# Placement, column interleaving and read direction of the split weight granules for the first input projection, the query projection and their neighbours

A Trainium2 kernel in Tile, reviewed for correctness before it was run.

## The reference

~~~python
import math
import jax, jax.numpy as jnp
from jax import lax
import numpy as np
D_MODEL = 2048
BATCH = 1
SEQ = 512
DEPTH = 1
MLA_HEADS = 16
QK_NOPE_DIM = 128
QK_ROPE_DIM = 64
V_HEAD_DIM = 128
Q_LORA_RANK = 768
KV_LORA_RANK = 512
ROPE_THETA = 10000.0
Q_BLOCK = 128
MLA_WIDTH = MLA_HEADS * V_HEAD_DIM
SGU_GROUPS = 16
SGU_CHUNK = 128
SGU_WIDTH = D_MODEL
SGU_GROUP_DIM = SGU_WIDTH // SGU_GROUPS
NORM_EPS = 1e-6
IN_SPLITS = (Q_LORA_RANK, KV_LORA_RANK, QK_ROPE_DIM, MLA_WIDTH,
             SGU_WIDTH, SGU_WIDTH, SGU_WIDTH, D_MODEL, D_MODEL)
IN_WIDTH = sum(IN_SPLITS)
kernel_name = "hybrid_mla_sgu_gated_block"
def rmsnorm(x, g):
    xf = x.astype(jnp.float32)
    y = xf * lax.rsqrt(jnp.mean(xf * xf, axis=-1, keepdims=True) + NORM_EPS)
    return (y * g.astype(jnp.float32)).astype(x.dtype)
def split_cols(t, sizes):
    idx = list(np.cumsum(sizes)[:-1])
    return jnp.split(t, idx, axis=-1)
def rope_tables(positions, dtype):
    inv_freq = 1.0 / (ROPE_THETA ** (jnp.arange(0, QK_ROPE_DIM, 2, dtype=jnp.float32) / QK_ROPE_DIM))
    ang = positions.astype(jnp.float32)[..., None] * inv_freq
    return jnp.cos(ang).astype(dtype), jnp.sin(ang).astype(dtype)
def apply_rope(t, cos, sin):
    t1, t2 = jnp.split(t, 2, axis=-1)
    return jnp.concatenate([t1 * cos - t2 * sin, t2 * cos + t1 * sin], axis=-1)
def causal_mla_attention(q_nope, q_rope, k_nope, k_rope, v):
    B, S, H, _ = q_nope.shape
    nb = S // Q_BLOCK
    scale = 1.0 / math.sqrt(QK_NOPE_DIM + QK_ROPE_DIM)
    qn = q_nope.reshape(B, nb, Q_BLOCK, H, QK_NOPE_DIM).transpose(1, 0, 2, 3, 4)
    qr = q_rope.reshape(B, nb, Q_BLOCK, H, QK_ROPE_DIM).transpose(1, 0, 2, 3, 4)
    kpos = jnp.arange(S)
    def one_block(args):
        qn_b, qr_b, blk = args
        s = (jnp.einsum('bqhd,bkhd->bhqk', qn_b, k_nope)
             + jnp.einsum('bqhd,bkd->bhqk', qr_b, k_rope))
        s = s.astype(jnp.float32) * scale
        qpos = blk * Q_BLOCK + jnp.arange(Q_BLOCK)
        mask = kpos[None, :] <= qpos[:, None]
        s = jnp.where(mask[None, None], s, -jnp.inf)
        p = jax.nn.softmax(s, axis=-1).astype(v.dtype)
        return jnp.einsum('bhqk,bkhd->bqhd', p, v)
    o = lax.map(one_block, (qn, qr, jnp.arange(nb)))
    return o.transpose(1, 0, 2, 3, 4).reshape(B, S, H * V_HEAD_DIM)
def chunked_causal_sgu(u, v, sgu_norm_g, w_spatial, b_spatial):
    B, S, _ = v.shape
    nc = S // SGU_CHUNK
    v = rmsnorm(v, sgu_norm_g)
    vc = v.reshape(B, nc, SGU_CHUNK, SGU_GROUPS, SGU_GROUP_DIM)
    tril = jnp.tril(jnp.ones((SGU_CHUNK, SGU_CHUNK), dtype=w_spatial.dtype))
    ws = w_spatial * tril[None]
    mixed = jnp.einsum('gts,bnsgd->bntgd', ws, vc) + b_spatial.T[None, None, :, :, None]
    return u * mixed.reshape(B, S, SGU_WIDTH)
def setup_inputs(seed: int = 0) -> dict:
    key = jax.random.key(seed)
    ks = jax.random.split(key, 16)
    L, D = DEPTH, D_MODEL
    f32 = jnp.float32
    def nrm(k, shape, fan_in, mult=1.0):
        return jax.random.normal(k, shape, f32) * (mult * fan_in ** -0.5)
    def gain(k, shape):
        return 1.0 + 0.01 * jax.random.normal(k, shape, f32)
    x = jax.random.normal(ks[0], (BATCH, SEQ, D), f32)
    c = jax.random.normal(ks[1], (BATCH, D), f32)
    positions = jnp.broadcast_to(jnp.arange(SEQ, dtype=jnp.int32)[None], (BATCH, SEQ))
    return {
        "x": x,
        "c": c,
        "positions": positions,
        "attn_norm_g": gain(ks[2], (L, D)),
        "w_ada": nrm(ks[3], (L, D, 3 * D), D, 0.1),
        "b_ada": 0.01 * jax.random.normal(ks[4], (L, 3 * D), f32),
        "w_in": nrm(ks[5], (L, D, IN_WIDTH), D),
        "q_norm_g": gain(ks[6], (L, Q_LORA_RANK)),
        "w_uq": nrm(ks[7], (L, Q_LORA_RANK, MLA_HEADS * (QK_NOPE_DIM + QK_ROPE_DIM)), Q_LORA_RANK),
        "kv_norm_g": gain(ks[8], (L, KV_LORA_RANK)),
        "w_ukv": nrm(ks[9], (L, KV_LORA_RANK, MLA_HEADS * (QK_NOPE_DIM + V_HEAD_DIM)), KV_LORA_RANK),
        "sgu_norm_g": gain(ks[10], (L, SGU_WIDTH)),
        "w_spatial": nrm(ks[11], (L, SGU_GROUPS, SGU_CHUNK, SGU_CHUNK), SGU_CHUNK),
        "b_spatial": 1.0 + 0.02 * jax.random.normal(ks[12], (L, SGU_GROUPS, SGU_CHUNK), f32),
        "w_out": nrm(ks[13], (L, D, D), D),
        "final_norm_g": gain(ks[14], (D,)),
    }
def reference(x, c, positions, attn_norm_g, w_ada, b_ada, w_in, q_norm_g, w_uq, kv_norm_g,
              w_ukv, sgu_norm_g, w_spatial, b_spatial, w_out, final_norm_g):
    B, S, D = x.shape
    cos, sin = rope_tables(positions, x.dtype)
    c_act = jax.nn.silu(c)
    for l in range(DEPTH):
        mod = c_act @ w_ada[l] + b_ada[l]
        shift, scale, gate = jnp.split(mod, 3, axis=-1)
        h = rmsnorm(x, attn_norm_g[l]) * (1.0 + scale[:, None]) + shift[:, None]
        proj = h @ w_in[l]
        q_lat, kv_lat, k_rope, z_mla, u, v, z_sgu, g_mla, g_sgu = split_cols(proj, IN_SPLITS)
        q = (rmsnorm(q_lat, q_norm_g[l]) @ w_uq[l]).reshape(B, S, MLA_HEADS, QK_NOPE_DIM + QK_ROPE_DIM)
        q_nope, q_rope = q[..., :QK_NOPE_DIM], q[..., QK_NOPE_DIM:]
        q_rope = apply_rope(q_rope, cos[:, :, None, :], sin[:, :, None, :])
        kv = (rmsnorm(kv_lat, kv_norm_g[l]) @ w_ukv[l]).reshape(B, S, MLA_HEADS, QK_NOPE_DIM + V_HEAD_DIM)
        k_nope, v_mla = kv[..., :QK_NOPE_DIM], kv[..., QK_NOPE_DIM:]
        k_rope = apply_rope(k_rope, cos, sin)
        y_mla = causal_mla_attention(q_nope, q_rope, k_nope, k_rope, v_mla) * jax.nn.silu(z_mla)
        y_sgu = chunked_causal_sgu(u, v, sgu_norm_g[l], w_spatial[l], b_spatial[l]) * jax.nn.silu(z_sgu)
        merged = jax.nn.sigmoid(g_mla) * y_mla + jax.nn.sigmoid(g_sgu) * y_sgu
        x = x + gate[:, None] * (merged @ w_out[l])
    return rmsnorm(x, final_norm_g)
_drawn_inputs = setup_inputs
def setup_inputs(seed=0):
    import zlib
    import numpy as np
    out = dict(_drawn_inputs(seed))
    spreads = {}
    factors = {'attn_norm_g': 8.0,
     'b_ada': 8.0,
     'q_norm_g': 8.0,
     'w_uq': 8.0,
     'kv_norm_g': 8.0,
     'w_ukv': 8.0,
     'sgu_norm_g': 8.0,
     'w_spatial': 3.948,
     'b_spatial': 8.0,
     'final_norm_g': 5.574}
    for name, (base, spread) in spreads.items():
        noise = np.random.default_rng([zlib.crc32(name.encode()), seed]).standard_normal(out[name].shape)
        drawn = base * np.exp(spread * noise) if base else spread * noise
        out[name] = __import__('jax').numpy.asarray(drawn.astype(out[name].dtype))
    for name, factor in factors.items():
        out[name] = (out[name] * factor).astype(out[name].dtype)
    return out
~~~

## The kernel before

This version passed the check below.

Parts that the change does not touch are left out, as marked.

~~~python
import math
from contextlib import ExitStack
import numpy as np
import concourse.bass as bass
import concourse.tile as tile
from concourse import mybir
from concourse.masks import make_identity
from concourse._compat import with_exitstack
F32 = mybir.dt.float32
F32R = mybir.dt.float32r
BF16 = mybir.dt.bfloat16
I32 = mybir.dt.int32
AF = mybir.ActivationFunctionType
ALU = mybir.AluOpType
AX = mybir.AxisListType
PSUM = bass.MemoryType.PSUM
P = 128
D = 2048
S = 512
KC = D // P
NB = S // P
H = 16
EPS = 1e-6
SCALE = 1.0 / math.sqrt(192.0)
NEG = -1.0e30
GW = 1024
SAME, GATES, VALUES = (0, 16), (16, 0), (48, 0)
PAD = (48, 16)
TYPES = "zgust"
PAIRS = [((t, h), (t, h + 1)) for h in range(0, 14, 2) for t in TYPES]
PAIRS[:0] = [(("g", 14), ("u", 14))]
PAIRS += [((t, 14), (t, 15)) for t in "st"]
VW = {"a": 512, "b": 384, "v": 320}
V0 = {"a": 0, "b": 1024, "v": 1792}
WARM = (32, 48)
CR = 8
DOTS = (3, 3, 4, 5, 5, 6, 7, 8, 9, 9, 10, 11, 11, 12, 12, 13, 13, 14, 14, 15, 16, 16, 16, 16)
FIXED = (0, 0, 0, 0, 2, 2, 2, 2, 2, 4, 4, 4, 6, 6, 8, 8, 10, 10, 12, 12, 14, 16, 16, 16)
SHIFT_AT = (17, 18, 19, 20, 21, 22, 23, 24, 25, 27, 28, 30, 31, 33, 34, 36)
INV_FREQ = np.array([
    0x3f800000, 0x3f3ff911, 0x3f0ff59a, 0x3ed7e89b, 0x3ea1e89b, 0x3e72d423, 0x3e361887, 0x3e088d77,
    0x3dcccccd, 0x3d99940d, 0x3d6655c2, 0x3d2cba15, 0x3d0186e3, 0x3cc2434f, 0x3c91ad39, 0x3c5a7bf2,
    0x3c23d70a, 0x3bf5b9b0, 0x3bb8449c, 0x3b8a2e77, 0x3b4f3e38, 0x3b1b690d, 0x3ae91528, 0x3aaec98e,
    0x3a83126f, 0x3a44948c, 0x3a136a16, 0x39dd1725, 0x39a5cb60, 0x3978a815, 0x393a7753, 0x390bd472,
], dtype=np.uint32).view(np.float32)
C_BADA, C_GX, C_GQ, C_GS, C_INVF, C_SGN = 0, 48, 64, 74, 90, 91
NVEC = 92
class Stream:
    def __init__(self, nc, raws, parts):
        self.nc = nc
        self.raws = raws
        self.his, self.los = ([(pool, tag + e, pad, None) for pool, tag in parts] for e, pad in zip("hl", PAD))
        self.next_raw = self.next_hi = self.next_lo = 0
        self.limit = None
        self.src, self.raw, self.hi, self.hl, self.early = [], {}, {}, {}, set()
        self.n_dma = self.n_cast = self.n_low = 0
        self.before = {}
        self.held, self.look = 0, len(raws)
    def add(self, ap, n, to=None, off=SAME, fetch=None, after=-1, fine=False):
        self.src.append((ap, n, to, off, fetch, after, fine))
        return len(self.src) - 1
    def dma_to(self, i):
        i = min(i, len(self.src) - 1 if self.limit is None else self.limit)
        while self.n_dma <= i:
            k = self.n_dma
            ap, n, _, _, fetch, after, fine = self.src[k]
            if after >= self.n_low or (ap is not None and self.held == len(self.raws)):
                return
            for f in self.before.pop(k, ()):
                f()
            t = None
            if ap is not None:
                pool, tags = self.raws[self.next_raw]
                self.next_raw = (self.next_raw + 1) % len(self.raws)
                self.held += 1
                if isinstance(tags, str):
                    tile_ = pool.tile([P, GW], F32, tag=tags, name=f"{tags}_{k}")
                    for part, c0, c1 in ap if isinstance(ap, list) else [(ap, 0, n)]:
                        self.nc.sync.dma_start(tile_[:, c0:c1], part)
                    t = [tile_[:, :n]]
                else:
                    assert fine
                    w = n // 2
                    t = [pool.tile([P, S], F32, tag=tag, name=f"{tag}_{k}")[:, :w] for tag in tags]
                    for e in range(2):
                        self.nc.sync.dma_start(t[e], ap[:, e * w:(e + 1) * w])
            self.raw[k] = fetch(t) if fetch else t
            self.n_dma += 1
    def more_raws(self, raws):
        self.raws = self.raws[self.next_raw:] + self.raws[:self.next_raw] + raws
        self.next_raw = len(self.raws) - len(raws)
    def tile(self, k, e, which, turn):
        if self.src[k][2] is not None:
            return None
        pool, tag, pad, at = which[turn]
        o = self.src[k][3][e] if at is None else at
        return pool.tile([P, GW + pad], F32R, tag=tag, name=f"{tag}_{k}")[:, o:o + GW]
    def pieces(self, k):
        n, fine = self.src[k][1], self.src[k][6]
        sls = [slice(0, n // 2), slice(n // 2, n)] if fine else [slice(0, n)]
        raw = self.raw[k]
        return [(sl, raw[0][:, sl] if len(raw) == 1 else raw[e]) for e, sl in enumerate(sls)]
    def cast_to(self, i):
        i = min(i, len(self.src) - 1)
        while self.n_cast <= i:
            k = self.n_cast
            self.dma_to(k)
            to = self.src[k][2]
            if to is not None:
                self.hi[k] = to()
            else:
                self.hi[k] = self.tile(k, 0, self.his, self.next_hi), None
                self.next_hi = (self.next_hi + 1) % len(self.his)
            self.n_cast += 1
            for sl, src in self.pieces(k):
                self.nc.scalar.copy(self.hi[k][0][:, sl], src)
    def split_to(self, i):
        i = min(i, len(self.src) - 1)
        while self.n_low <= i:
            k = self.n_low
            self.cast_to(k)
            hi, lo = self.hi.pop(k)
            if lo is None:
                lo = self.tile(k, 1, self.los, self.next_lo)
                self.next_lo = (self.next_lo + 1) % len(self.los)
            for sl, src in self.pieces(k):
                self.nc.vector.tensor_tensor(out=lo[:, sl], in0=src, in1=hi[:, sl].bitcast(F32), op=ALU.subtract)
            self.n_low += 1
            self.held -= self.src[k][0] is not None and k not in self.early
            del self.raw[k]
            self.hl[k] = (hi, lo)
    def get(self, i, ahead=1, cast=None):
        self.split_to(i + ahead)
        if cast is not None:
            self.cast_to(cast)
        self.dma_to(self.n_low - 1 + self.look)
        return self.hl.pop(i)
@with_exitstack
def trunk_layer(ctx, tc, xT, xn, c, vecs, pos, wada, w1, w2, wv, wv3, wv4, wh, wh15, wq, wqr, wk, wvv, wo, wsT, bsp, gfin, out,
                dbg=None):
    nc = tc.nc
    ACT, DVE, PE, DMA = nc.scalar, nc.vector, nc.tensor, nc.sync
    LEFT, RIGHT = "left", "right"
    def tt(out, in0, in1, op):
        DVE.tensor_tensor(out=out, in0=in0, in1=in1, op=op)
    def stt(out, in0, scalar, in1, op0, op1, **kw):
        DVE.scalar_tensor_tensor(out=out, in0=in0, scalar=scalar, in1=in1, op0=op0, op1=op1, **kw)
    def ts(out, in0, s1, s2, op0, op1=None):
        if op1 is None:
            DVE.tensor_scalar(out=out, in0=in0, scalar1=s1, scalar2=None, op0=op0)
        else:
            DVE.tensor_scalar(out=out, in0=in0, scalar1=s1, scalar2=s2, op0=op0, op1=op1)
    def mm3(ps, ah, al, bh, bl, start, stop):
        PE.matmul(ps, ah, bh, start=start, stop=False)
        PE.matmul(ps, ah, bl, start=False, stop=False)
        PE.matmul(ps, al, bh, start=False, stop=stop)
    def hilo(hi, lo, src):
        ACT.copy(hi, src)
        tt(lo, src, hi.bitcast(F32), ALU.subtract)
    def pool(name, side=LEFT, **kw):
        return tc.tile_pool(name=name, bufs=1, side=side, reuse_waits="tile", **kw)
    class Scope:
        def __init__(self, *a, **kw):
            self.g = pool(*a, **kw)
            self.p = self.g.__enter__()
        def close(self):
            self.g.__exit__(None, None, None)
    uid = [0]
    def nt(p, shape, dt, tag, **kw):
        uid[0] += 1
        return p.tile(shape, dt, tag=tag, name=f"{tag}_{uid[0]}", **kw)
    def bcast(src, n):
        return bass.AP(tensor=src.tensor, offset=src.offset, ap=[[0, P], [1, n]])
    ctx.enter_context(tc.manual_schedule())
    cst = ctx.enter_context(pool("cst"))
    wp = ctx.enter_context(pool("w"))
    edge = ctx.enter_context(pool("edge", side=RIGHT))
    nt(edge, [P, 24], F32, "edge")
    latp = Scope("lat", side=RIGHT)
# ... lines 180 to 201 left out
    ssv = nt(cst, [P, NB, 5], F32, "ssv")
    rv = nt(cst, [P, NB], F32, "rv")
    cosT = nt(latp.p, [P, S], F32, "cosT")
    sinT = nt(latp.p, [P, S], F32, "sinT")
    dram = ctx.enter_context(tc.tile_pool(name="dram", bufs=1, space=bass.MemoryType.DRAM))
    def scratch(name, shape):
        return dram.tile(shape, F32, name=name, tag=name)
    gate_row = scratch("gate_row", [KC, P])
    c_row = scratch("c_row", [1, D])
    v_d = scratch("v_d", [NB, P, D])
    kr_d = scratch("kr_d", [NB, P, 64])
    lat_d = [scratch(f"lat_d{i}", [P, S]) for i in range(13)]
    rope_d = scratch("rope_d", [3, P, P])
    latn_d = [scratch(f"latn_d{i}", [P, S]) for i in range(10)]
    out_d = {t: [scratch(f"{t}_d{i}", [8, P, S]) for i in range(2)] for t in "gt"}
    lat = [nt(latp.p, [P, S], F32, f"lat{i}") for i in range(13)]
    def row_sum(hi, lo):
        ps = bank()
        PE.matmul(ps, ones, hi, start=True, stop=False)
        PE.matmul(ps, ones, lo, start=False, stop=True)
        return ps
    def rstd_from(out, ssq, n):
        ACT.activation(out, ssq, AF.Sqrt, bias=eps, scale=1.0 / n)
        DVE.reciprocal(out=out, in_=out)
    g1 = [ws.add(w1[k], GW) for k in range(KC)]
    g2 = [ws.add(w2[k], 640) for k in range(KC)]
    c1 = [None]
    chain = [None] * 4
    wpair = {"a": wv, "b": wv3}
    def onto(t, src):
        nc.gpsimd.dma_start(t, src, accum_op=ALU.add)
    def both(t, src):
        w = t[0].shape[-1]
        for e, half in enumerate(t):
            onto(half, src[:, e * w:(e + 1) * w])
        return t
    def chain_load(i, c, n):
        chain[i] = t = nt(c1[0].p, [P, GW], F32, f"raw{4 + i}")
        DMA.dma_start(t[:, :n], wpair[c][0, i])
        return [t[:, :n]]
    def chain_add(i, src, n):
        return both([chain[i][:, :n]], src)
    gv, last_of = [], {}
    steps = [("v", "", i) for i in range(8)]
    steps += [(kind[0], p, i) for kind in ("a1", "b1", "a5", "a6", "b5", "a2", "a73", "a4") for i in range(4) for p in kind[1:]]
    steps += [("b", p, int(i)) for p, i in "70 30 71 31 60 61 62 63 72 32 20 21 22 23 73 33 40 41 42 43".split()]
    for cc, p, i in steps:
        if cc == "v":
            g = ws.add([(wv4[i], 0, 640), (wh[H - 2, 0, i // 4][:, i % 4 * 256:(i % 4 + 1) * 256], 640, 896)], 896)
        else:
            w, n = wpair[cc], 2 * VW[cc]
            if p in "1573":
                g = ws.add(w[int(p in "73"), i + 4 * (p in "57")], n, fine=True)
            elif p == "6" and cc == "a":
                g = ws.add(None, n, fetch=lambda t, i=i, n=n: [chain[i][:, :n]], fine=True)
            elif p == "6":
                g = ws.add(w[1, i], n, fetch=lambda t, i=i, n=n: (chain_load(i, "b", n), t)[1], after=last_of[i], fine=True)
            else:
                src = w[int(p == "2"), 4 + i]
                g = ws.add(None, n, fetch=lambda t, i=i, src=src, n=n: chain_add(i, src, n), after=last_of[i], fine=True)
            if p in "624":
                last_of[i] = g
        gv.append(g)
    gq, gr, gk, gvv = {}, {}, {}, {}
    def cut(t, n):
        w = n // 2
        return [t[0][:, e * w:(e + 1) * w] if len(t) == 1 else t[e] for e in range(2)]
    def add_raw(i):
        g, n = gv[steps.index(("b", "6", i))], 2 * VW["b"]
        ws.dma_to(g)
        for c, t in zip(cut([chain[i]], n), cut(ws.raw[g], n)):
            tt(c, c, t, ALU.add)
        ws.raw[g] = [chain[i][:, :n]]
        ws.early.add(g)
        ws.held -= 1
    def add_22(c, i):
        g3, g7, n = gv[steps.index((c, "3", i))], gv[steps.index((c, "7", i))], 2 * VW[c]
        ws.dma_to(g3)
        for t, u in zip(cut(ws.raw[g3], n), cut(ws.raw[g7], n)):
            tt(t, t, u, ALU.add)
    ws.limit = gv[-1]
    gr[0] = ws.add(wqr[0], 768)
    gq[0] = ws.add(wq[0], 768)
    gk[0] = ws.add(wk[0], 512)
    gvv[0] = ws.add(wvv[0], 1024, off=VALUES)
    for h in range(1, H):
        gq[h] = ws.add(wq[h], 768)
        if h % 2 == 1 and h + 1 < H:
            gr[(h + 1) // 2] = ws.add(wqr[(h + 1) // 2], 768)
        gk[h] = ws.add(wk[h], 512)
        if h % 2 == 0:
            gvv[h // 2] = ws.add(wvv[h // 2], 1024, off=VALUES)
    dp = [None]
    def last_tiles(i):
        return [nt(dp[0].p, [P, GW], F32R, f"V{2 * i + e}") for e in range(2)]
    def chain_out(i):
        chain[i] = t = nt(dp[0].p, [P, GW], F32, f"ch{i}")
        DMA.dma_start(t, wo[0, i])
    go = {(cg, i): ws.add(wo[cg, i], GW) for cg in (2, 3) for i in range(8)}
    for p in "1672345":
        for i in range(2 if p == "5" else 0, 4):
            if p in "157":
                g = ws.add(wo[int(p == "7"), i + 4 * (p != "1")], GW, to=(lambda i=i: last_tiles(i)) if p == "5" else None,
                           fine=p == "7" and i == 0)
            elif p == "3":
                g = ws.add(wo[1, i], GW, fetch=lambda t, i=i: both(t, wo[1, 4 + i]))
            elif p == "6":
                g = ws.add(None, GW, fetch=lambda t, i=i: [chain[i][:, :]])
            else:
                src, by = wo[int(p == "2"), 4 + i], go["6" if p == "2" else "2", i]
                g = ws.add(None, GW, fetch=lambda t, i=i, src=src: chain_add(i, src, GW), after=by)
            go[p, i] = g
    seq = list(go.values())
    pend = []
    def get(i, ahead=1, run=1, cast=None):
        r = ws.get(i, ahead, cast)
        fs, pend[:] = pend[:run], pend[run:]
        for f in fs:
# ... lines 320 to 360 left out
    def load_before(granule, f, *a):
        ws.before.setdefault(granule, []).append(lambda: f(*a))
    load_before(g1[0], lambda: (ada_load(KC), DMA.dma_start(vec, vecs)))
    for j in range(KC):
        if j > 0:
            load_before(g1[j], ada_load, KC + j)
        load_before(g1[j], lambda j: DMA.dma_start(xt[j], xT[j]), j)
        load_before(SHIFT_AT[j], ada_load, j)
    load_before(g1[3], lambda: DMA.dma_start(c_row, cact[0:1]))
    hh, hl, hx = [None] * KC, [None] * KC, [None] * KC
    def parts_tiles(j):
        hx[j] = nt(hp.p, [P, 2, S], F32R, f"h{j}")
# ... lines 373 to 383 left out
    def warm_up(n):
        for _ in range(n):
            PE.matmul(warm[:, :P], zero, zero, start=True, stop=True)
    warm_up(WARM[0])
    cps = [bank() for _ in range(4)]
    per = CR // 4
    for q in range(4):
        for r in range(per):
            sl = slice(r * (S // per), (r + 1) * (S // per))
            for e in range(2):
                PE.matmul(cps[q][:, sl], pick[:, q * per + r], csplit[:, e], start=e == 0, stop=e == 1)
    for q, sl in enumerate(quarters):
        ACT.copy(cact[:, sl], cps[q])
    ada_dot(KC)
    warm_up(WARM[1])
    nc.gpsimd.affine_select(out=mask, in_=mask, compare_op=ALU.is_ge, fill=NEG, base=0,
                            pattern=[[-1, P]], channel_multiplier=1)
    ps1 = [bank() for _ in range(8)]
    sq = None
    for j in range(KC):
        if j > 0:
            ada_dot(KC + j)
        A = gxA[:, j:j + 1]
        ts(A, dots[:, KC + j:KC + j + 1], b1[:, j:j + 1], vec[:, C_GX + j:C_GX + j + 1], ALU.add, ALU.mult)
        if j > 1:
            wH, wL = get(g1[j], ahead=0)
        hh[j], hl[j] = parts_tiles(j)
        if j == 0:
            ts(hh[j], xt[j], A, None, ALU.mult)
        else:
            ACT.activation(hh[j], xt[j], AF.Copy, scale=A)
        stt(hl[j], xt[j], A, hh[j].bitcast(F32), ALU.mult, ALU.subtract)
        if j < 2:
            wH, wL = get(g1[j], ahead=0)
        if sq is not None:
            tt(ssx, ssx, sq, ALU.add)
        sq = square_of(j)
        cols = [slice(m * P, (m + 1) * P) for m in range(8)]
        if j < 2:
            for e, (a, b) in enumerate(((wH, hh[j]), (wH, hl[j]), (wL, hh[j]))):
                for m in range(8):
                    PE.matmul(ps1[m], a[:, cols[m]], b, start=j == 0 and e == 0, stop=False)
        else:
            for m in range(8):
                mm3(ps1[m], wH[:, cols[m]], wL[:, cols[m]], hh[j], hl[j], False, j == KC - 1)
    tt(ssx, ssx, sq, ALU.add)
    n_dot = 0
    def dot_to(n):
        nonlocal n_dot
        while n_dot < min(n, KC):
            ada_dot(n_dot)
            n_dot += 1
    n_fix, rows_left = 0, []
    def fix_to(n, between=None):
        nonlocal n_fix
        for f in rows_left:
            f()
        rows_left.clear()
        if n_fix >= min(n, KC):
            if between:
                between()
            return
        js = range(n_fix, min(n, KC))
        assert n_dot >= js[-1] + 1
        n_fix = js[-1] + 1
        cols = slice(js[0], n_fix)
        tt(shift[:, cols], dots[:, cols], vec[:, C_BADA + js[0]:C_BADA + n_fix], ALU.add)
        ts_ = []
        for j in js:
# ... lines 453 to 455 left out
        for j, t in zip(js, ts_):
            hh[j], hl[j] = parts_tiles(j)
            ACT.activation(hh[j], t, AF.Identity, bias=shift[:, j:j + 1])
        if between:
            between()
        for j, t in zip(js, ts_):
            stt(hl[j], t, shift[:, j:j + 1], hh[j].bitcast(F32), ALU.add, ALU.subtract)
            rows_left.append(lambda t=t, j=j: ACT.activation(xt[j], t, AF.Identity, bias=shift[:, j:j + 1]))
    ws.split_to(g2[0])
    for m in range(8):
        ACT.copy(lat[m], ps1[m])
    dot_to(2)
    ws.split_to(g2[1])
    pr = bank()
    PE.matmul(pr, ones.bitcast(F32), ssx, start=True, stop=True)
    ACT.activation(rx, pr, AF.Sqrt, bias=eps, scale=1.0 / D)
    ps2 = [bank() for _ in range(5)]
    for j in range(KC):
        wH, wL = get(g2[j])
        for m in range(5):
            sl = slice(m * P, (m + 1) * P)
            mm3(ps2[m], wH[:, sl], wL[:, sl], hh[j], hl[j], j == 0, j == KC - 1)
        if j < NB:
            DVE.reciprocal(out=rx[:, j * P:(j + 1) * P], in_=rx[:, j * P:(j + 1) * P])
        dot_to(DOTS[j])
        fix_to(FIXED[j])
    for m in (0, 3, 1, 2, 4):
        pend.append(lambda m=m: ACT.copy(lat[8 + m], ps2[m]))
    sums, early = {}, {}
    left, right = slice(0, S // 2), slice(S // 2, S)
    raw_sums, pair_41, pair_2 = {}, {}, {}
    def make_sums(j):
        u, v = xt[j], xt[j + 8]
        a, b = (nt(xq.p, [P, S], F32, "t", bufs=2) for _ in range(2)) if j == 7 else (v, u)
        tt(a[:, right], u[:, right], v[:, right], ALU.subtract)
        tt(b[:, right], u[:, left], u[:, right], ALU.subtract)
        tt(b[:, left], a[:, right], u[:, left], ALU.subtract)
        tt(a[:, left], b[:, left], v[:, left], ALU.add)
        raw_sums[j] = a, b
    def split_41(j):
        tags = [(c1[0].p, f"e{2 * j + e}") if j < 4 else (xp.p, f"x{2 * j + e}") for e in range(2)]
        hi, lo = pair_41[j] = [nt(pl, [P, S], F32R, tag) for pl, tag in tags]
        hilo(hi, lo, raw_sums[j][0])
    def split_23(j):
        s2 = pair_2[j] = nt(xp.p, [P, 2, 256], F32R, f"x{(j + 7) % 8}")
        b = raw_sums[j][1]
        hilo(s2[:, 0], s2[:, 1], b[:, left])
        hilo(hh[j][:, right], hl[j][:, right], b[:, right])
    made, leaving = [], []
    def store(dst, src):
# ... lines 506 to 513 left out
    def keep(p, tag, ps, w=S, bufs=1):
        t = nt(p, [P, S], F32, tag, bufs=bufs)
        ACT.copy(t[:, :w], ps)
        return t
    psv, kept_v = {}, {}
# ... lines 519 to 539 left out
    WHERE = {"b1": ("cosT", "sinT"), "a6": ("lat8", "lat3"), "a2": ("lat12", "lat0"), "ay": ("cosT", "sinT"), "b6": ("lat8", "lat9"), "b2": ("lat10", "lat0"),
# ... lines 541 to 544 left out
    def corner(c, n, which):
        w = VW[c]
        if which == "d":
            t, y = kept_v[c + "6", n], kept_v[c + "2", n]
            tt(t[:, :w], t[:, :w], y[:, :w], ALU.subtract)
            return
        if which == "11":
# ... lines 552 to 556 left out
        elif which == "22":
            t, ps = kept_v.pop((c + "6", n)), psv[c + "3"][n]
            tt(t[:, :w], t[:, :w], ps, ALU.subtract)
        elif which == "21":
            t, ps = kept_v.pop((c + "3", n)), kept_v.pop(("ay", n))[:, :w] if c == "a" else psv[c + "y"][n]
# ... lines 562 to 566 left out
    def quarter(c0, toks):
        return lambda c: (hh[c0 + c][:, toks], hl[c0 + c][:, toks])
    def of_41(toks):
        return lambda c: (pair_41[c][0][:, toks], pair_41[c][1][:, toks])
# ... lines 571 to 573 left out
    def keep_z14():
        z14[0] = keep(latp.p, "lat11", psv["z"][0])
    def block(c, p, i, wH, wL):
        w = VW[c]
        key = c + ("y" if p in "124" else p)
        opens = p in "13567"
        if i == 0 and opens:
            open_banks(key, w)
        for k in range(2):
# ... lines 583 to 585 left out
            for n in range(2):
                tk = slice(n * P, (n + 1) * P)
                st = ch == 0 and opens
                for m, (x_, w_) in enumerate(((xh, wH), (xh, wL), (xl, wH))):
                    PE.matmul(psv[key][n], x_[:, tk], w_[:, sl], start=st and m == 0, stop=ch == 7 and m == 2,
                              skip_group_check=True)
    def at_step(t_, f, *a):
        early.setdefault(t_, []).append(lambda: f(*a))
# ... lines 594 to 603 left out
    for t_, f, *a in ((16, keep_v, "a", "1", 0), (19, keep_v, "a", "1", 1), (20, corner, "a", 0, "11"), (21, corner, "a", 1, "11"),
# ... lines 605 to 620 left out
        at_step(t_, f, *a)
    def run_step(t_, wH, wL):
        c, p, i = steps[t_]
        if c == "v":
# ... lines 625 to 680 left out
    FIRST, EVAC, GATE, SPLIT, BACK, MISC, LOAD = range(7)
# ... lines 682 to 712 left out
    A_, B_ = [(wp, "wraw0"), (wp, "wraw1"), (c1[0].p, "raw4")], [(wp, "wraw2"), (c1[0].p, "raw5")]
# ... lines 714 to 735 left out
    def split(s, cast):
# ... lines 737 to 744 left out
        return hi, lo, src
    def split_low(hi, lo, src):
        tt(lo, src, hi.bitcast(F32), ALU.subtract)
    def by_transfer(k):
# ... lines 749 to 955 left out
    def rope_make():
# ... lines 957 to 979 left out
        def plus(o, x, k, y):
            rope.append((0.25, lambda: stt(new(o), t[x], k, t[y], ALU.mult, ALU.add)))
        def frac(src, k, first=False):
            times("d", src, k)
            two(rnd, "e", "d", m23)
# ... lines 985 to 1092 left out
    for lo_, hi_, dim in ((0, 6, 768), (6, 10, 512)):
        for f, us in ((lat_sq, 0.69), (lat_norm, 0.75)):
            for i in range(lo_, hi_):
# ... lines 1096 to 1100 left out
                n += 1
            if f is lat_sq:
                on(s_ + 1, MISC, lat_rstd, dim)
                s_ += 2
# ... lines 1105 to 1108 left out
    def rope_load():
        tables.extend([slot("cosT"), slot("sinT")])
        for n, t in enumerate(tables):
            for b in range(4):
                DMA.dma_start(t[32 * b:32 * b + 32].rearrange("f (n w) -> f n w", w=P),
                              rope_d[n and 1 + b % 2].rearrange("(n f) w -> f n w", f=32))
    on(s_lat, LOAD, rope_load)
    kr = [None]
# ... lines 1117 to 1121 left out
    def key_turn():
        pk = bank()
        for n in range(NB):
            PE.transpose(pk[:, n * P:(n + 1) * P], kr[1][:, n].rearrange("p a b -> p (a b)"), ident)
        kr[0] = slot("rx")
        ACT.copy(kr[0], pk)
    def key_rotary(i):
        if i == 0:
# ... lines 1130 to 1136 left out
    def swapped(m2, src):
        for b in range(4):
            s_, d_ = slice(32 * b, 32 * b + 32), slice(32 * (b ^ 1), 32 * (b ^ 1) + 32)
            ACT.copy(m2[d_], src[s_])
    def rotate(out, src, m1, m2):
        tt(m1, src, tables[0], ALU.mult)
# ... lines 1143 to 1150 left out
    gp = {}
    def gate_load(n, p, tile):
        q, j = divmod(n, KC)
        if ("c", q) not in gp:
            gp["c", q] = nt(p, [P, S], F32, "cq")
            DMA.dma_start(gp["c", q], bass.AP(tensor=c_row.tensor, offset=c_row.offset + q * S, ap=[[0, P], [1, S]]))
        gp[n] = tile()
        DMA.dma_start(gp[n], wada[2 * KC + j][:, q * S:(q + 1) * S])
    def gate_dot(n):
# ... lines 1160 to 1165 left out
    for n in range(2 * KC):
        free = used[-1] if n == KC else used[-2]
        on(free, LOAD, lambda n=n: gate_load(n, sg[0].p, lambda: slot(f"lat{11 + n % 2}")))
        used.append(place(max(free + 7, used[-1] + 1), 0.8, gate_dot, n))
    lh, ll = [None] * 10, [None] * 10
    lat_n = []
    def lat_fetch():
# ... lines 1173 to 1176 left out
    def lat_split(i):
        lh[i], ll[i] = parts_tiles(i)
        g = vec[:, C_GQ + i:C_GQ + i + 1]
        ACT.activation(lh[i], lat_n[i], AF.Copy, scale=g)
        stt(ll[i], lat_n[i], g, lh[i].bitcast(F32), ALU.mult, ALU.subtract)
    def to_attention():
        nonlocal bp, tp
# ... lines 1184 to 1195 left out
    def first_weights(n):
        ws.limit = gr[0] + n
        ws.dma_to(ws.limit)
    on(last[3] - 1, LOAD, first_weights, 0)
    on(last[3], LOAD, first_weights, 1)
    on(last[4] - 1, LOAD, first_weights, 2)
    on(n_slots - 2, SPLIT, lambda: ws.split_to(gr[0]))
    on(n_slots - 1, MISC, lambda: ws.split_to(gq[0]))
    on(n_slots - 1, LOAD, first_weights, 3)
    bp = tp = None
    for s in range(-4, 0):
        done[0] = s
        wH, wL = get_step(n_steps + s, run=0)
        if s == -1:
            xq.close()
            mis = Scope("more")
            sg[0] = Scope("sgu")
        run(s, FIRST, EVAC, GATE)
        run_step(n_steps + s, wH, wL)
        run(s, SPLIT, BACK, MISC, LOAD)
        stores()
# ... lines 1217 to 1239 left out
    for s, (p, k) in enumerate(order):
# ... lines 1241 to 1244 left out
        begin(p, k)
        ps, rt_, (wH, wL) = bank_for(p, k), rights[p], split_of.pop(s)
        cols = [slice(c * P, (c + 1) * P) for c in range(8)]
        first = p in (1, 5, 6)
        for c in range(8):
            xh, xl = rt_(c)
            PE.matmul(ps[:, :256], wH[:, cols[c]], xh, start=c == 0 and first, stop=False, skip_group_check=True)
            PE.matmul(ps[:, :256], wH[:, cols[c]], xl, start=False, stop=False, skip_group_check=True)
            PE.matmul(ps[:, :256], wL[:, cols[c]], xh, start=False, stop=c == 7, skip_group_check=True)
        run(s, MISC, LOAD)
    done[0] = n_slots
# ... lines 1256 to 1270 left out
    def at(name, dt, shape=(P, S)):
# ... lines 1272 to 1275 left out
            kept[i] = parts_tiles(i)
        t = kept[i][e]
        return t if dt is F32R else t.bitcast(F32)
    krh, krl = at("krh", F32R), at("krl", F32R)
    hilo(krh, krl, kr[0])
    ring[:], n_bank[0] = [3, 4, 5, 6, 7, 1, 2], 0
    c1[0].close()
    ga = Scope("G")
    g2p = Scope("G2")
    full = Scope("full")
    gt, vt = [None] * H, [None] * H
    def fetch(h):
        vt[h] = nt(bp.p, [P, S], F32, f"b{h}")
        DMA.dma_start(vt[h], out_d["t"][h // 8][h % 8])
        gt[h] = nt((ga if h < 8 else g2p).p, [P, S], F32, f"g{h}")
        DMA.dma_start(gt[h], out_d["g"][h // 8][h % 8])
    for h in range(2, H):
        load_before(gk[h], fetch, h)
    qt, kt, vv, qs = {}, {}, {}, {}
    def qproj(h, meanwhile=None):
        wH, wL = get(gq[h])
        if meanwhile:
            meanwhile()
        ps = bank()
        for k in range(6):
            sl = slice(k * P, (k + 1) * P)
            mm3(ps, wH[:, sl], wL[:, sl], lh[k], ll[k], k == 0, k == 5)
        qh, ql = at("qh", F32R), at("ql", F32R)
        q0 = nt(full.p, [P, P], F32, "q0")
        ACT.copy(q0, ps[:, :P])
        hilo(qh[:, P:], ql[:, P:], ps[:, P:])
        qt[h] = (qh, ql, q0)
    def rproj(p):
        wH, wL = get(gr[p])
        ps = bank_at(0)
        for k in range(6):
            sl = slice(k * P, (k + 1) * P)
            mm3(ps, wH[:, sl], wL[:, sl], lh[k], ll[k], k == 0, k == 5)
        return ps
    def rfinish(p, src, m2):
        r = at("r", F32)
        rotate(r, src, at("m1", F32), m2)
        a, b = at("qsa", F32R), at("qsb", F32R)
        lo_, hi_ = slice(0, 64), slice(64, 128)
        ACT.copy(a[lo_], r[lo_])
        ACT.copy(b[hi_], r[hi_])
        tt(a[hi_], r[lo_], a[lo_].bitcast(F32), ALU.subtract)
        tt(b[lo_], r[hi_], b[hi_].bitcast(F32), ALU.subtract)
        qs[2 * p], qs[2 * p + 1] = a, b
    def kproj(h):
        wH, wL = get(gk[h])
        ps = bank()
        for k in range(4):
            sl = slice(k * P, (k + 1) * P)
            mm3(ps, wH[:, sl], wL[:, sl], lh[6 + k], ll[6 + k], k == 0, k == 3)
        return ps
    def kfinish(h, ps):
        kh, kl = at("kh", F32R), at("kl", F32R)
        k0 = nt(full.p, [P, P], F32, "k0")
        ACT.copy(k0, ps[:, :P])
        hilo(kh, kl, ps)
        kt[h] = (kh, kl, k0)
    def vproj(p):
        wH, wL = get(gvv[p])
        pss = []
        for t2 in range(2):
            ps = bank().rearrange("p (n w) -> p n w", n=2)
            for n in range(2):
                tk = slice((2 * t2 + n) * P, (2 * t2 + n + 1) * P)
                for k in range(4):
                    sl = slice(k * 256, (k + 1) * 256)
                    mm3(ps[:, n], lh[6 + k][:, tk], ll[6 + k][:, tk], wH[:, sl], wL[:, sl], k == 0, k == 3)
            pss.append(ps)
        def finish():
            vv[p] = []
            v3 = nt(full.p, [P, 256], F32, "v3")
            ACT.copy(v3, pss[1][:, 1])
            for t2, ps in enumerate(pss):
                vh = at(f"vh{t2}", F32R, (P, 2, 256))
# ... lines 1355 to 1360 left out
    def scores(h):
# ... lines 1362 to 1366 left out
        for i in (3, 2, 1, 0):
# ... lines 1368 to 1370 left out
            if i > 0:
                mm3(ps, qh[:, q], ql[:, q], kh[:, :n], kl[:, :n], True, False)
            else:
                PE.matmul(ps, q0, k0, start=True, stop=False)
            PE.matmul(ps, q2[:, q], krh[:, :n], start=False, stop=False)
            PE.matmul(ps, q2[:, q], krl[:, :n], start=False, stop=True)
        return dst
    def softmax(dst, between=None):
# ... lines 1379 to 1401 left out
    def transposes(pr_, js):
# ... lines 1403 to 1405 left out
        for j in js:
            for i in range(j, NB):
                PE.transpose(ps[:, o:o + P], pr_[i][:, j * P:(j + 1) * P], ident)
                o += P
        th = at(f"th{js[0]}", F32R)[:, :w]
# ... lines 1411 to 1417 left out
        def finish():
            n = w - P * (NB - 1 in js)
            if n < w:
                parts[NB - 1] = nt(full.p, [P, P], F32, "p3")
                ACT.copy(parts[NB - 1], ps[:, n:])
            hilo(th[:, :n], tl[:, :n], ps[:, :n])
            return parts
        return finish
    mh, ml = [None] * H, [None] * H
    def pv(h, parts):
        ps = bank()
        hc = slice((h % 2) * P, (h % 2 + 1) * P)
        for j in range(NB):
            if j < NB - 1:
                vh, vl = vv[h // 2][j // 2]
                mm3(ps[:, j * P:], vh[:, j % 2, hc], vl[:, j % 2, hc], parts[j][0], parts[j][1], j == 0, False)
            else:
                PE.matmul(ps[:, j * P:], vv[h // 2][2][:, hc], parts[j], start=False, stop=True)
        return ps
    def merge_a(h, ps):
# ... lines 1438 to 1462 left out
    def gate_to_row():
        pg = bank_at(0)
        PE.transpose(pg[:KC, :P], gate, ident)
        row = nt(tp, [P, S], F32, "sig", bufs=3)[:KC, :P]
        DVE.tensor_copy(row, pg[:KC, :P])
# ... lines 1468 to 1481 left out
    def out_granule(cg, i, banks, **kw):
        wH, wL = get(go[cg, i], **kw)
        for k in range(2):
            j = 2 * i + k
            sl = slice(k * 512, (k + 1) * 512)
            for n in range(NB):
                tk = slice(n * P, (n + 1) * P)
                mm3(banks[n], mh[j][:, tk], ml[j][:, tk], wH[:, sl], wL[:, sl], j == 0, j == H - 1)
    for h in range(H):
        if h == H - 1:
# ... lines 1492 to 1494 left out
        pair = h // 2 + 1
        first = go[2, 0] if not more else gr[pair] if not odd and 2 * pair < H else None
        pr_ = softmax(dst, (lambda: ws.split_to(first)) if first is not None else None)
        if more:
            qproj(h + 1, lambda: merge(1 if h == H - 2 else None))
# ... lines 1500 to 1582 left out
    def hold(name, n, ps, pl, tag):
        held[name, n] = t = nt(pl, [P, S], F32, tag, bufs=3 if tag == "sig" else 1)
        ACT.copy(t, ps)
    def add_row(y, cols, t, out_):
        tt(out_, t, grow[:, cols], ALU.mult)
        tt(y, out_, y, ALU.add)
# ... lines 1589 to 1592 left out
    def plain_row(n, cg):
# ... lines 1594 to 1597 left out
        else:
            at_out((17, 18, 29, 30)[n], square, ps, y, n, 1)
    def weigh(t, cols, eng=None):
        (eng or DVE).tensor_tensor(out=t, in0=t, in1=gfb[:, cols], op=ALU.mult)
    def c11(n):
# ... lines 1603 to 1746 left out
def kernel(**inputs):
# ... lines 1748 to 1751 left out
    aps = {n: nc.dram_tensor(f"in_{n}", a.shape, mybir.dt.from_np(a.dtype), kind="ExternalInput").ap()
           for n, a in arrays.items()}
    aps["out"] = nc.dram_tensor("out_0", (NB, P, D), F32, kind="ExternalOutput").ap()
# ... lines 1755 to 1758 left out
def layouts(inputs):
    A = {k: np.asarray(v) for k, v in inputs.items()}
# ... lines 1761 to 1769 left out
    put("vecs", np.concatenate([
        A["b_ada"][0].reshape(48, P).T, A["attn_norm_g"][0].reshape(KC, P).T, A["q_norm_g"][0].reshape(6, P).T,
        A["kv_norm_g"][0].reshape(4, P).T, A["sgu_norm_g"][0].reshape(H, P).T,
        np.tile(INV_FREQ, 4)[:, None], sgn.astype(np.float32)[:, None]], axis=1))
# ... lines 1774 to 1801 left out
~~~

## The change

The change varies where each weight granule sits in its padded hi/lo tile. It also varies the stride at which the matmuls read the granule's columns, so that stationary operands differ from one granule to the next. `Stream` gains a per-granule `step`: the hi cast and the lo subtraction scatter the columns through `by_step`, and `of_step` gathers them back at the matmul. For heads 8 and up, the query projection also streams its moving operand backwards and reads the PSUM result backwards. The products should be the same as before.

~~~diff
--- before.py
+++ after.py
@@ -32,8 +32,19 @@
 PAIRS += [((t, 14), (t, 15)) for t in "st"]
 VW = {"a": 512, "b": 384, "v": 320}
 V0 = {"a": 0, "b": 1024, "v": 1792}
 WARM = (32, 48)
+STEPS1, STEPSQ = (2, 4, 2, 1), (1, 2, 1, 2)
+def off1(n):
+    return 16 * (n % 4) + (8 if n // 4 == 2 and n % 4 < 3 else 0)
+def of_step(w, m, step):
+    if step == 1:
+        return w[:, m * P:(m + 1) * P]
+    return w[:, m // step * step * P:(m // step + 1) * step * P].rearrange("p (i e) -> p e i", e=step)[:, m % step]
+def by_step(t, n, step, apart):
+    if step == 1:
+        return t
+    return t[:, :n].rearrange("p (g i e) -> p g e i" if apart else "p (g e i) -> p g e i", e=step, i=P)
 CR = 8
 DOTS = (3, 3, 4, 5, 5, 6, 7, 8, 9, 9, 10, 11, 11, 12, 12, 13, 13, 14, 14, 15, 16, 16, 16, 16)
 FIXED = (0, 0, 0, 0, 2, 2, 2, 2, 2, 4, 4, 4, 6, 6, 8, 8, 10, 10, 12, 12, 14, 16, 16, 16)
 SHIFT_AT = (17, 18, 19, 20, 21, 22, 23, 24, 25, 27, 28, 30, 31, 33, 34, 36)
@@ -55,8 +66,9 @@
         self.src, self.raw, self.hi, self.hl, self.early = [], {}, {}, {}, set()
         self.n_dma = self.n_cast = self.n_low = 0
         self.before = {}
         self.held, self.look = 0, len(raws)
+        self.step = {}
     def add(self, ap, n, to=None, off=SAME, fetch=None, after=-1, fine=False):
         self.src.append((ap, n, to, off, fetch, after, fine))
         return len(self.src) - 1
     def dma_to(self, i):
@@ -93,14 +105,18 @@
         if self.src[k][2] is not None:
             return None
         pool, tag, pad, at = which[turn]
         o = self.src[k][3][e] if at is None else at
-        return pool.tile([P, GW + pad], F32R, tag=tag, name=f"{tag}_{k}")[:, o:o + GW]
+        return pool.tile([P, GW + pad], F32R, tag=tag, name=f"{tag}_{k}")[:, o:o + min(GW, GW + pad - o)]
     def pieces(self, k):
         n, fine = self.src[k][1], self.src[k][6]
         sls = [slice(0, n // 2), slice(n // 2, n)] if fine else [slice(0, n)]
         raw = self.raw[k]
         return [(sl, raw[0][:, sl] if len(raw) == 1 else raw[e]) for e, sl in enumerate(sls)]
+    def stepped(self, k, out, src, hi=None):
+        n, step = self.src[k][1], self.step.get(k, 1)
+        r = [by_step(out, n, step, True), by_step(src, n, step, False)]
+        return r if hi is None else r + [by_step(hi, n, step, True)]
     def cast_to(self, i):
         i = min(i, len(self.src) - 1)
         while self.n_cast <= i:
             k = self.n_cast
@@ -112,9 +128,9 @@
                 self.hi[k] = self.tile(k, 0, self.his, self.next_hi), None
                 self.next_hi = (self.next_hi + 1) % len(self.his)
             self.n_cast += 1
             for sl, src in self.pieces(k):
-                self.nc.scalar.copy(self.hi[k][0][:, sl], src)
+                self.nc.scalar.copy(*self.stepped(k, self.hi[k][0][:, sl], src))
     def split_to(self, i):
         i = min(i, len(self.src) - 1)
         while self.n_low <= i:
             k = self.n_low
@@ -123,9 +139,10 @@
             if lo is None:
                 lo = self.tile(k, 1, self.los, self.next_lo)
                 self.next_lo = (self.next_lo + 1) % len(self.los)
             for sl, src in self.pieces(k):
-                self.nc.vector.tensor_tensor(out=lo[:, sl], in0=src, in1=hi[:, sl].bitcast(F32), op=ALU.subtract)
+                o, r, h = self.stepped(k, lo[:, sl], src, hi[:, sl].bitcast(F32))
+                self.nc.vector.tensor_tensor(out=o, in0=r, in1=h, op=ALU.subtract)
             self.n_low += 1
             self.held -= self.src[k][0] is not None and k not in self.early
             del self.raw[k]
             self.hl[k] = (hi, lo)
@@ -222,10 +239,10 @@
         return ps
     def rstd_from(out, ssq, n):
         ACT.activation(out, ssq, AF.Sqrt, bias=eps, scale=1.0 / n)
         DVE.reciprocal(out=out, in_=out)
-    g1 = [ws.add(w1[k], GW) for k in range(KC)]
-    g2 = [ws.add(w2[k], 640) for k in range(KC)]
+    g1 = [ws.add(w1[k], GW, off=(off1(k), 16 * (k // 2 % 2))) for k in range(KC)]
+    g2 = [ws.add(w2[k], 640, off=(4 * k, 16 + 4 * ((5 * k + 3) % 16))) for k in range(KC)]
     c1 = [None]
     chain = [None] * 4
     wpair = {"a": wv, "b": wv3}
     def onto(t, src):
@@ -279,19 +296,22 @@
         ws.dma_to(g3)
         for t, u in zip(cut(ws.raw[g3], n), cut(ws.raw[g7], n)):
             tt(t, t, u, ALU.add)
     ws.limit = gv[-1]
-    gr[0] = ws.add(wqr[0], 768)
-    gq[0] = ws.add(wq[0], 768)
-    gk[0] = ws.add(wk[0], 512)
+    def q_off(h):
+        return 16 * (h % 4), 16 + 16 * ((h + h // 4 + 1) % 4)
+    gr[0] = ws.add(wqr[0], 768, off=(8, 32))
+    gq[0] = ws.add(wq[0], 768, off=q_off(0))
+    gk[0] = ws.add(wk[0], 512, off=(0, 80))
     gvv[0] = ws.add(wvv[0], 1024, off=VALUES)
     for h in range(1, H):
-        gq[h] = ws.add(wq[h], 768)
+        gq[h] = ws.add(wq[h], 768, off=q_off(h))
         if h % 2 == 1 and h + 1 < H:
-            gr[(h + 1) // 2] = ws.add(wqr[(h + 1) // 2], 768)
-        gk[h] = ws.add(wk[h], 512)
+            gr[(h + 1) // 2] = ws.add(wqr[(h + 1) // 2], 768, off=(8 * (h // 2 + 2), 24 + 8 * (h // 2 * 3 % 8)))
+        gk[h] = ws.add(wk[h], 512, off=(4 * h, 80 + 4 * (7 * h % 16)))
         if h % 2 == 0:
             gvv[h // 2] = ws.add(wvv[h // 2], 1024, off=VALUES)
+    ws.step.update({g: STEPSQ[h // 4] for h, g in gq.items()})
     dp = [None]
     def last_tiles(i):
         return [nt(dp[0].p, [P, GW], F32R, f"V{2 * i + e}") for e in range(2)]
     def chain_out(i):
@@ -417,16 +437,16 @@
             wH, wL = get(g1[j], ahead=0)
         if sq is not None:
             tt(ssx, ssx, sq, ALU.add)
         sq = square_of(j)
-        cols = [slice(m * P, (m + 1) * P) for m in range(8)]
+        cut_ = STEPS1[j // 4]
         if j < 2:
             for e, (a, b) in enumerate(((wH, hh[j]), (wH, hl[j]), (wL, hh[j]))):
                 for m in range(8):
-                    PE.matmul(ps1[m], a[:, cols[m]], b, start=j == 0 and e == 0, stop=False)
+                    PE.matmul(ps1[m], of_step(a, m, cut_), b, start=j == 0 and e == 0, stop=False)
         else:
             for m in range(8):
-                mm3(ps1[m], wH[:, cols[m]], wL[:, cols[m]], hh[j], hl[j], False, j == KC - 1)
+                mm3(ps1[m], of_step(wH, m, cut_), of_step(wL, m, cut_), hh[j], hl[j], False, j == KC - 1)
     tt(ssx, ssx, sq, ALU.add)
     n_dot = 0
     def dot_to(n):
         nonlocal n_dot
@@ -1296,11 +1316,12 @@
         wH, wL = get(gq[h])
         if meanwhile:
             meanwhile()
         ps = bank()
+        step, turn = STEPSQ[h // 4], -1 if h >= 8 else 1
         for k in range(6):
-            sl = slice(k * P, (k + 1) * P)
-            mm3(ps, wH[:, sl], wL[:, sl], lh[k], ll[k], k == 0, k == 5)
+            mm3(ps, of_step(wH, k, step), of_step(wL, k, step), lh[k][:, ::turn], ll[k][:, ::turn], k == 0, k == 5)
+        ps = ps[:, ::turn]
         qh, ql = at("qh", F32R), at("ql", F32R)
         q0 = nt(full.p, [P, P], F32, "q0")
         ACT.copy(q0, ps[:, :P])
         hilo(qh[:, P:], ql[:, P:], ps[:, P:])
~~~

## The check

The check is the build for the chip, then a run in the instruction-level simulator with its race detector on. The run must end, and the outputs must be finite and agree with the reference within bounds. The ways it can end:

A. it passes
B. a data race: two accesses to the same memory (SBUF, PSUM or DRAM) that nothing orders, a PSUM bank conflict among them
C. a semaphore race: a wait that different increments can meet, or an increment or clear that is not ordered with a wait and can change what the wait sees
D. deadlock or hang: instructions wait on each other for ever, whether the build finds the cycle, the simulator stops, or the run times out
E. NaN or inf turns up in an output or on the way
F. wrong values: finite, but they differ from the reference by more than the check allows
G. a read of memory that was never written or still holds another tile's data, or an access out of bounds
H. the build refuses the kernel: no space, an operand or instruction that the hardware rules do not allow, or a check of the builder such as low-precision accumulation
I. the chip stops the program with an error

## The review, before the run

**Interleave: writer against reader.** This is the riskiest part, because a layout written in one place must match a stride read in another.

The writer is `stepped`, which takes `step = self.step.get(k, 1)`. The only line that fills that dictionary is `ws.step.update({g: STEPSQ[h // 4] for h, g in gq.items()})`.

- Query granules with step 2: the source is `(g e i)` and the destination `(g i e)`, so column `256g+128e+i` lands at `256g+2i+e`. `of_step(w, m, 2)` reads `256(m//2)+2i+m%2`. With `m = 2g+e` the two agree. 768 divides into 3 groups, and three free dimensions suffice for the copy and the subtraction. The update runs before any query granule is cast.
- First-projection granules: the reader uses `cut_ = STEPS1[j // 4]`, which is 2, 4, 2, 1. No `g1` index is ever put into `ws.step`, so `stepped` falls back to 1 and the hi and lo tiles stay contiguous. The diff does not touch `layouts`, so `w1` arrives in the order that the old slices `m*P:(m+1)*P` needed.

Worked out for `ps1[0]`, row 1, where the right column is 1:
- j = 0..3 and 8..11 use step 2 and read column 2.
- j = 4..7 use step 4 and read column 4.
- Only j = 12..15 read column 1.

All sixteen chunks accumulate into one bank, so the sum mixes contraction chunks of different columns. This is not a permutation that could be undone later. The hi and lo parts are misread alike, so the split does not help either.

`ps1` is copied to `lat[0..7]`, which hold all 768 query latents and 256 of the 512 key/value latents. Wrong latents pass through the norm, the scores and the values. The query-norm, `w_uq`, kv-norm and `w_ukv` factors are 8 each, so attention weights and values move far beyond rounding. Every number stays finite.

**Uninitialised or out-of-bounds reads.** The strided reads for `g1` stay within columns 0..1023, and all 1024 are written. They touch valid bytes of the right tile, so the simulator has nothing to refuse.

**Offsets against tile width.** Hi tiles are 1072 wide and lo tiles 1040.
- `g1`: hi offset at most 48, lo at most 16, so the full 1024 columns remain.
- `g2`: lo at most 76, leaving 964 for 640.
- `gq`: lo at most 64, leaving 976 for 768.
- `gr`: hi at most 64 and lo at most 80, leaving 1008 and 960 for 768.
- `gk`: lo at most 140, leaving 900 for 512.

The new `min(GW, GW + pad - o)` keeps each slice inside its tile. All offsets are whole fp32 elements, so the element-alignment rule on the Trainium skill's SBUF page holds.

**Reversed query projection.** For `h >= 8` the moving operand is `lh[k][:, ::-1]` and bank column c holds token 511−c. `ps = ps[:, ::turn]` restores token order before `q0`, `qh` and `ql` are filled. Hi and lo parts are reversed together. The values are right.

**Ordering, slots and semaphores.** Tags, tile sizes, rotation and the order of casts, subtractions and matmuls are unchanged. The same tiles carry the same dependencies. Accumulation flags and banks are unchanged, and one matmul output is still at most 512 columns.

**Build.** A strided float32r stationary operand and a negative step on a moving operand are new forms in the visible code. Both step along the free dimension only and are ordinary element steps. Some refusal risk remains.

**Least trust:** `of_step(wH, m, cut_)` in the first projection, whose stride has no matching entry in `ws.step`.

A 2%, B 1%, C 0.5%, D 0.5%, E 1%, F 89%, G 1%, H 4.5%, I 0.5%.

Forecast: F.

## The result

The version gave wrong values.

~~~text
output 0 (1, 512, 2048): relative error 5.250e-01 (under 2e-2 is asked for); farthest at (0, 259, 1911): 1.76311194896698 for -47.983821868896484
~~~

## Why

**The fault.** The change has two halves that must agree for each granule. One half scatters columns when the hi and lo tiles are written: `stepped` with `self.step.get(k, 1)`. The other half gathers them at the matmul: `of_step`.

For the query projection both halves take the same number. `ws.step.update({g: STEPSQ[h // 4] for h, g in gq.items()})` registers the step, and `qproj` reads with `step, turn = STEPSQ[h // 4], ...`.

For the first input projection only the reader was given a step: `cut_ = STEPS1[j // 4]` with `STEPS1 = (2, 4, 2, 1)`. No line puts a member of `g1` into `ws.step`, so both the cast and the subtraction fall back to step 1 and leave the columns in source order. `layouts` is outside the diff. The earlier version passed while reading the same `w1` through `slice(m * P, (m + 1) * P)`, so the source order is the plain one.

**The arithmetic.** Output row i of `ps1[m]` should use column 128m + i.
- With step 2 and m = 2g + e, it uses 256g + 2i + e. That equals 256g + 128e + i only for e = 0, i = 0 and for e = 1, i = 127.
- With step 4 and m = 4g + e, it uses 512g + 4i + e. That is right only for e = 0, i = 0 and for e = 3, i = 127.
- With step 1 it is always right.

Chunks j = 0 to 11 therefore read wrong columns and j = 12 to 15 read right ones. Only latent columns 0, 511, 512 and 1023 come out whole.

All sixteen chunks add into the same banks, so every other latent is a sum of pieces of different weight columns. No later reordering could undo it. `wH` and `wL` are misread in the same way, so each product is an accurate product of the wrong column.

**How it reaches the message.** `ps1` goes to `lat[0]` to `lat[7]`. The bounds `((0, 6, 768), (6, 10, 512))` show that these are all the query latents and the first 256 of the 512 key/value latents. Scores and values are then wrong.

All the columns read lie inside 0 to 1023 and were written, so no read is refused and nothing becomes NaN. The run ends with finite values and a relative error of 5.250e-01.

**Repair.** None is shown. The smallest one that keeps the intent is a line directly after the definition of `g1`, before any cast: `ws.step.update({g: STEPS1[k // 4] for k, g in enumerate(g1)})` (not run). 1024 columns divide into 4 groups at step 2 and 2 groups at step 4, so `by_step` fits. Setting `STEPS1` to ones would also remove the mismatch, at the price of dropping the interleave there (not run). Either would remove this mismatch, because writer and reader would then agree.

**Not settled.** No run isolates the other parts. The new offsets, the interleave of the query granules and the reversed streaming for `h >= 8` come out right on reading, but a run with only the `g1` mismatch removed is not shown. The position of the worst element, (0, 259, 1911), does not tell one cause from another.

## On a chip

The fault would do the same harm on a chip: the matmuls read valid, written bytes of the wrong weight columns, so the outputs would be finite and wrong with no error raised. This rests on the addresses in the code; no chip run is shown.

## The review in hindsight

The review named the fault and the right letter. The deciding step was to list who fills `ws.step`: "No `g1` index is ever put into `ws.step`, so `stepped` falls back to 1". It then checked that the diff does not touch `layouts`, which closed another place where the columns could have been permuted in advance.

Working out one row (columns 2, 4, 2, 1 over the four groups of chunks) showed that the accumulation mixes columns, so the result could not be a harmless permutation. The claim that every number stays finite agrees with the result.

Its judgement that the reversed query projection is right remains a reading. The failed run neither confirms nor denies it.

## What to carry to other kernels

When a change stores data in a permuted order and reads it back by a stride, list every reader that uses the stride and, for each, the line that gives the writer the same stride. A lookup with a default, such as `self.step.get(k, 1)`, lets a missing entry pass silently as the plain layout. A strided read that stays inside a fully written tile gives a check for unwritten memory nothing to refuse; here it was the comparison with the reference that showed the mistake. Work out one element that is not a fixed point of the permutation, because the first and last columns of a group can agree by accident.
